# A change to a kernel

A Trainium2 kernel in raw Bass. Each change is traced through the code before it is run; then its result is given, and at the end why.

## The inputs

From the reference program:

~~~python
D_MODEL = 1024
BATCH = 1
SEQ = 256
DEPTH = 2
GRID_W = 64
CTX_LEN = 256
ROPE_THETA = 10000.0
NORM_EPS = 1e-6
NEG_INF = -1e30
BLOCK = 128
WINDOW = 128
A_HEADS = 8
A_KV_HEADS = 2
A_HEAD_DIM = 64
B_HEADS = 4
B_QK_DIM = 64
B_V_DIM = 2 * B_QK_DIM
A_Q_W = A_HEADS * A_HEAD_DIM
A_KV_W = A_KV_HEADS * A_HEAD_DIM
B_QK_W = B_HEADS * 2 * B_QK_DIM
B_V_W = B_HEADS * B_V_DIM
AB_Q_W = A_Q_W + B_QK_W
AB_IN_W = AB_Q_W + 2 * A_KV_W + B_QK_W + B_V_W
AB_OUT_W = A_Q_W + B_V_W
C_HEADS = 16
C_Q_LORA = 384
C_KV_LORA = 256
C_NOPE = 64
C_ROPE = 32
C_V = 64
C_IN_W = C_Q_LORA + C_KV_LORA + C_ROPE
C_OUT_W = C_HEADS * C_V
FFN_HIDDEN = ((8 * D_MODEL + 3 * 256 - 1) // (3 * 256)) * 256
N_EVEN = (DEPTH + 1) // 2
N_ODD = DEPTH // 2
F32 = jnp.float32
DEPTH_2 = 1
HGRN_HEADS = 4
HGRN_DK = 128
HGRN_DV = 128
HGRN_WIDTH = HGRN_HEADS * HGRN_DK
HGRN_CHUNK = 64
SGU_GROUPS = 4
SGU_CHUNK = 128
SGU_WIDTH = 512
SGU_GROUP_DIM = SGU_WIDTH // SGU_GROUPS
N_EXPERTS = 16
EXPERT_FF = 2048
def setup_inputs(seed=0):
    out = dict(first_inputs(seed))
    for name, value in second_inputs(seed + 1).items():
        if name != "x":
            out[name + "_2"] = value
    return out
def setup_inputs(seed=0):
    import zlib
    import numpy as np
    out = dict(_drawn_inputs(seed))
    spreads = {}
    factors = {'ab_sink': 8.0,
     'diff_lambda': 2.82,
     'diff_subln_g': 2.972,
     'mla_q_norm_g': 8.0,
     'mla_kv_norm_g': 3.647,
     'ctx_2': 6.524,
     'c_ctx_2': 8.0,
     'ada_b_2': 2.875,
     'norm_mix_w_2': 3.489,
     'norm_ffn_w_2': 3.742,
     'hgrn_lb_logits_2': 8.0,
     'hgrn_norm_w_2': 8.0,
     'sgu_norm_w_2': 6.056,
     'sgu_b_2': 6.521}
    for name, (base, spread) in spreads.items():
        noise = np.random.default_rng([zlib.crc32(name.encode()), seed]).standard_normal(out[name].shape)
        drawn = base * np.exp(spread * noise) if base else spread * noise
        out[name] = jnp.asarray(drawn.astype(out[name].dtype))
    for name, factor in factors.items():
        out[name] = (out[name] * factor).astype(out[name].dtype)
    return out
~~~

## The kernel

This version passes the check below. Parts that the changes do not touch are left out, as marked.

~~~python
import math
from contextlib import ExitStack
import concourse.bass as bass
import numpy as np
from concourse import mybir
ALU = mybir.AluOpType
ACT = mybir.ActivationFunctionType
F32 = mybir.dt.float32
U8 = mybir.dt.uint8
AX_X = mybir.AxisListType.X
P = 128
D = 1024
KD = D // P
# ... lines 14 to 20 stand in the diff
NEG = -1e30
WINDOW = 128
AH, AKV, DH = 8, 2, 64
BH, BV = 4, 128
FFN = ((8 * D + 3 * 256 - 1) // (3 * 256)) * 256
KF = FFN // P
# ... lines 27 to 32 left out
NE, EF, CAP = 16, 2048, 32
LEVELS = [64, 32, 16, 8, 4, 2, 1]
SLOTS = 6
SLOT = 4096
BANKS = 8
# ... lines 38 to 56 left out
def tables():
# ... lines 58 to 63 left out
    def rope(dim):
# ... lines 65 to 67 left out
        row = (t // GRID_W).astype(np.float32)[:, None] * inv
# ... lines 69 to 72 left out
        for half in (0, 2 * q):
# ... lines 74 to 113 left out
class Signal:
    def __init__(self, sem):
        self.sem, self.planned = sem, 0
    def plan(self, n):
        base = self.planned
        self.planned += n
        return base
def build(nc, A, tab_f, tab_m, vrows, out):
    es = ExitStack()
    with es:
        def sb(name, shape, dt=F32):
            return es.enter_context(nc.sbuf_tensor(name, shape, dt))
        def sem(name):
            return es.enter_context(nc.semaphore(name))
        ring = sb("ring", [P, SLOTS, SLOT])
        X = sb("X", [P, KD, T2])
# ... lines 130 to 134 left out
        MOD = sb("MOD", [P, 3, 48, 2])
        AMP = sb("AMP", [P, 3, 2, KD, 2])
        GATE = sb("GATE", [P, 2, 2, KD, 2])
        RS = sb("RS", [P, T2])
        SC = sb("SC", [P, KD, 2, 32])
# ... lines 140 to 142 left out
        LB = sb("LB", [P, 6, 8])
        SGS = sb("SGS", [P, 16])
        RTR = sb("RTR", [P, 72])
        ps = es.enter_context(nc.psum_tensor("ps", [P, BANKS, 512], F32))
# ... lines 147 to 149 left out
        def vec(name, i=0, n=1):
            return VEC[:, VT[name] + i:VT[name] + i + n]
        ident, ones = ft("ident"), ft("ones")
        def ar(off, *dims):
            n = int(np.prod(dims))
            a = AR[:, off:off + n]
            if len(dims) == 1:
                return a
            names = "abc"[:len(dims)]
            return a.rearrange(f"p ({' '.join(names)}) -> p {' '.join(names)}", **dict(zip(names, dims)))
        small_loaded = sem("small_loaded")
        slot_loaded = [sem(f"slot_loaded{i}") for i in range(SLOTS)]
        weights_used = sem("weights_used")
        bank_full = [sem(f"bank_full{i}") for i in range(BANKS)]
# ... lines 164 to 192 left out
        squares_ready = [Signal(sem(f"squares_ready_{n}")) for n in ("x", "ctx")]
        folded = [Signal(sem(f"folded_{n}")) for n in ("x", "ctx")]
        rstd_ready = [Signal(sem(f"rstd_ready_{n}")) for n in ("x", "ctx")]
        scaled_ready = [Signal(sem(f"scaled_ready_{n}")) for n in ("x", "ctx")]
# ... lines 197 to 202 stand in the diff
        probs_ready = Signal(sem("probs_ready"))
        o_ready = Signal(sem("o_ready"))
        lat_ready = Signal(sem("lat_ready"))
        logf_ready = Signal(sem("logf_ready"))
        jobs, job_at = [], {}
        def job(label, *dmas):
            job_at[label] = len(jobs)
            jobs.append(dmas)
        def rows(w, r0, r1, c0, c1):
            k, n = (r1 - r0) // P, c1 - c0
            return (lambda s: ring[:, s, 0:k * n].rearrange("p (k n) -> p k n", k=k),
                    w[r0:r1, c0:c1].rearrange("(k p) n -> p k n", p=P))
        def runs(w, r0, r1):
# ... lines 216 to 226 stand in the diff
                def dst(half):
# ... lines 228 to 235 stand in the diff
        def ab_out_jobs(name, which):
            for i in which:
                job((name, i), rows(A["ab_w_out"][0], 0, D, i * 512, (i + 1) * 512))
        ada_jobs(0, range(4))
        ab_in_job(0)
        ab_in_job(1)
        ada_jobs(0, range(4, 6))
# ... lines 243 to 253 stand in the diff
        job("mla_q", rows(mw, 0, D, 0, QL))
        job("mla_kv", rows(mw, 0, D, QL, QL + KVL + ROPE))
# ... lines 256 to 262 stand in the diff
        for i in range(11):
            c = [512, 1024, 1536, 0, 2048, 2560, 3072, 3584, 4096, 4608, 5120][i]
            job(("in2", i), rows(A["w_in_2"][0], 0, D, c, c + 512))
        job("branch_a", rows(A["w_branch_a_2"][0], 0, 512, 0, D))
        job("branch_b", rows(A["w_branch_b_2"][0], 0, 512, 0, D))
        for i in range(2):
            job(("out2", i), rows(A["w_out_2"][0], 0, D, i * 512, (i + 1) * 512))
        for e in range(NE):
            for i in range(8):
                w = A[("expert_w_gate_2", "expert_w_up_2")[i // 4]][0, e]
# ... lines 273 to 276 left out
        loaded_at = []
# ... lines 278 to 282 left out
        def take(pe, key, fixed=False):
            b = BANKS - 1 if fixed else sum(n for n in takes[:TURN]) % TURN
            use = takes[b]
            takes[b] += 1
            place[key] = (b, use + 1)
            if use:
                pe.wait_ge(bank_free[b], use)
            return b
        def mm(out_, lhsT, rhs, start, stop, full=None):
            m = nc.tensor.matmul(out_, lhsT=lhsT, rhs=rhs, start=start, stop=stop)
            if full is not None:
                m.then_inc(bank_full[full], 1)
            elif owed[0]:
                m.then_inc(weights_used, 1)
                owed[0] -= 1
            return m
        def weights(pe, label):
            j = job_at[label]
            pe.wait_ge(slot_loaded[j % SLOTS], loaded_at[j])
            return ring[:, j % SLOTS, :]
        def used():
            owed[0] += 1
            assert owed[0] == 1
        def full_of(eng, key):
            b, use = place[key]
            eng.wait_ge(bank_full[b], use)
            return b
        def freed(eng, key):
            b, use = place[key]
            eng.wait_ge(bank_free[b], use)
        def pe_dense(pe, key, w, col, H_, T, K=KD, M=P, pre=None):
            b = take(pe, key)
            for k in range(K):
                if pre is not None:
                    pre.ready(pe, k)
                mm(ps[0:M, b, 0:T], w[:, k, col:col + M], H_[:, k, 0:T], k == 0, k == K - 1,
                   b if k == K - 1 else None)
        class Chain:
            def __init__(self, eng, own):
                self.eng, self.own, self.n = eng, own, 0
            def step(self, ins):
                self.n += 1
                ins.then_inc(self.own, 1)
                self.eng.wait_ge(self.own, self.n)
            def mark(self, ins, sig, value):
                s = sig.sem if isinstance(sig, Signal) else sig
                ins.then_inc(s, 1)
                self.eng.wait_ge(s, value)
            def free(self, ins, key):
                b, use = place[key]
                ins.then_inc(bank_free[b], 1)
                self.eng.wait_ge(bank_free[b], use)
        V = nc.vector
        S = nc.scalar
# ... lines 337 to 342 left out
        def pe_vectors(pe):
            pe.wait_ge(small_loaded, SMALL)
            for i in range(3):
                b = take(pe, ("vec", i))
                nc.tensor.transpose(ps[:, b, 0:P], VROW[:, i, :], ident).then_inc(bank_full[b], 1)
        def dve_vectors(c):
# ... lines 349 to 351 left out
                c.free(V.tensor_copy(VEC[:, i * P:(i + 1) * P], ps[:, b, 0:P]), ("vec", i))
            V.tensor_scalar(LAM[:, 4:5], vec("subln"), 1.0 - LAM_INIT, None, ALU.mult).then_inc(vec_ready, 1)
        def act_cond(c):
            c.eng.wait_ge(vec_ready, 1)
            for i, n in enumerate(("c", "c_ctx", "c_2", "c_ctx_2")):
                ins = S.activation(SC[:, :, i // 2, i % 2], vec(n, 0, 8), ACT.Silu)
                if i < 3:
                    c.step(ins)
            ins.then_inc(cond_ready, 1)
            smooth_table()
        def dve_small(c):
# ... lines 363 to 367 left out
            lo = [LB[:, i, :].rearrange("p (d h) -> p d h", d=2) for i in range(6)]
# ... lines 369 to 376 left out
        def dve_lam(c):
# ... lines 378 to 380 left out
            c.step(V.tensor_tensor(LB[:, 3, :], LB[:, 1, :], LB[:, 2, :], ALU.add))
            c.step(V.reciprocal(LB[:, 4, :], LB[:, 3, :]))
# ... lines 383 to 390 stand in the diff
                take(pe, ("ada", l, g), fixed=True)
            b = place[("ada", l, g)][0]
            w = weights(pe, ("ada", l, n)).rearrange("p (k n) -> p k n", k=2)
            for kk in range(2):
                k = 2 * i + kk
                for j in range(4):
                    mm(ps[32 * j:32 * j + 32, b, :], SC[:, k, l // 2, :], w[:, kk, j * 512:(j + 1) * 512],
                       k == 0, k == 7, b if k == 7 and j == 3 else None)
            used()
        def pe_ada_turn(pe, l, g):
# ... lines 401 to 415 stand in the diff
            dst = MOD[:, l, 16 * g:16 * g + 16, :].rearrange("p (j i) s -> p j i s", j=4)
            c.free(V.tensor_copy(dst, src), ("adaT", l, g))
        def dve_mods(c, l, lo=0, hi=6):
            n = 8 * (hi - lo)
            bias = vec(f"ada_b{l}", 8 * lo, n).unsqueeze(2).broadcast_to([P, n, 2])
            c.step(V.tensor_tensor(MOD[:, l, 8 * lo:8 * hi, :], MOD[:, l, 8 * lo:8 * hi, :], bias, ALU.add))
            for w in range(2):
                if lo <= 3 * w + 1 < hi:
                    g = vec("norm_g", (l * 4 + 2 * w) * 8, 8) if l < 2 else vec(("norm_mix", "norm_ffn")[w], 0, 8)
                    c.step(V.scalar_tensor_tensor(out=AMP[:, l, w, :, :], in0=MOD[:, l, 24 * w + 8:24 * w + 16, :],
                                                  scalar=1.0, in1=g.unsqueeze(2).broadcast_to([P, 8, 2]),
                                                  op0=ALU.add, op1=ALU.mult))
                if l < 2 and lo <= 3 * w + 2 < hi:
                    g = vec("norm_g", (l * 4 + 2 * w + 1) * 8, 8).unsqueeze(2).broadcast_to([P, 8, 2])
                    c.step(V.tensor_tensor(GATE[:, l, w, :, :], MOD[:, l, 24 * w + 16:24 * w + 24, :], g, ALU.mult))
        def pe_adaln0(pe):
            pe.wait_ge(cond_ready, 1)
            for n in range(4):
                pe_ada_job(pe, 0, n)
            pe_ada_turn(pe, 0, 0)
        def dve_adaln0(c):
# ... lines 437 to 452 stand in the diff
                b = take(pe, (name, n))
                for a in range(2):
                    for t in range(2):
                        m = nc.tensor.transpose(ps[:, b, a * TX + t * P:a * TX + (t + 1) * P],
                                                stage[:, t0 + t, (2 * n + a) * P:(2 * n + a + 1) * P], ident)
                m.then_inc(bank_full[b], 1)
        def dve_load(c, name, half):
            for n in range(4):
                b = full_of(c.eng, (name, n))
                c.free(V.tensor_copy(X[:, 2 * n:2 * n + 2, HALF[half]], ps[:, b, :].rearrange("p (a t) -> p a t", a=2)),
# ... lines 463 to 472 left out
        class Pre:
# ... lines 474 to 487 left out
            def act_shift(self, c):
                for k in range(KD):
                    c.eng.wait_ge(scaled_ready[self.half].sem, self.sc + k + 1)
                    c.mark(S.activation(H[:, k, self.t], H[:, k, self.t], ACT.Identity,
                                        bias=MOD[:, self.l, 24 * self.w + k, self.half:self.half + 1]),
# ... lines 493 to 518 left out
        class Post:
            def __init__(self, name, l, w, half, Y, acc):
                self.name, self.l, self.w, self.half, self.t, self.Y = name, l, w, half, HALF[half], Y
                self.ACC, self.SQ = ar(acc, TX), (ar(acc + TX, TX), ar(acc + 2 * TX, TX))
                self.sq = squares_ready[half].plan(KD)
                self.fold = folded[half].plan(KD - 1)
                self.rs = rstd_ready[half].plan(1)
                self.x = x_ready[half].plan(KD)
            def act_chunk(self, c, k):
                b = full_of(c.eng, (self.name, k))
                if k >= 3:
                    c.eng.wait_ge(folded[self.half].sem, self.fold + k - 2)
                c.mark(S.activation(self.SQ[(k - 1) % 2] if k else self.ACC, ps[:, b, 0:TX], ACT.Square),
                       squares_ready[self.half], self.sq + k + 1)
                c.free(S.activation(self.Y(k), ps[:, b, 0:TX], ACT.Copy,
                                    scale=GATE[:, self.l, self.w, k, self.half:self.half + 1]), (self.name, k))
            def act_rs(self, c):
                act_rstd(c, ("sum", self.name), rstd_ready[self.half], self.rs, D, TX, RS[:, self.t])
            def pe(self, pe):
                b = take(pe, ("sum", self.name))
                pe.wait_ge(folded[self.half].sem, self.fold + KD - 1)
                mm(ps[:, b, 0:TX], ones, self.ACC, True, True, b)
            def dve_chunk(self, c, k):
                if k:
                    c.eng.wait_ge(squares_ready[self.half].sem, self.sq + k + 1)
                    c.mark(V.tensor_tensor(self.ACC, self.ACC, self.SQ[(k - 1) % 2], ALU.add), folded[self.half],
                           self.fold + k)
            def dve_add(self, c, k):
                if k == 0:
                    c.eng.wait_ge(rstd_ready[self.half].sem, self.rs + 1)
                freed(c.eng, (self.name, k))
                c.step(V.tensor_tensor(self.Y(k), self.Y(k), RS[:, self.t], ALU.mult))
                c.mark(V.tensor_tensor(X[:, k, self.t], X[:, k, self.t], self.Y(k), ALU.add), x_ready[self.half],
                       self.x + k + 1)
        def act_norms(c, post, pre):
            post.act_rs(c)
            pre.act(c, lambda e, k: e.wait_ge(x_ready[post.half].sem, post.x + k + 1))
# ... lines 556 to 562 left out
        PR = ar(12288, 2, 2, 512)
        PT = ar(14336, 2, 4, P)
# ... lines 565 to 568 left out
        class Attention:
# ... lines 570 to 578 left out
            def pe(self, pe):
                n = len(self.units)
                given = 0
                for i, u in enumerate(self.units):
# ... lines 583 to 590 left out
                    m.then_inc(bank_full[b], 1)
# ... lines 592 to 601 left out
            def dve_stats(self, c, i):
# ... lines 603 to 610 left out
                if u.sink is not None:
                    c.step(V.tensor_scalar(st[:, 0:1], st[:, 0:1], u.scale, u.sink, ALU.mult, ALU.max))
                    ins = V.tensor_scalar(st[:, 2:3], st[:, 0:1], -1.0, None, ALU.mult)
                else:
                    ins = V.tensor_scalar(st[:, 2:2 + n], st[:, 0:n], -u.scale, None, ALU.mult)
# ... lines 616 to 628 left out
            def act(self, c):
# ... lines 630 to 632 left out
                for i, u in enumerate(self.units):
# ... lines 634 to 636 left out
                    dst = PT[:, i % 2, 0:u.nk // P, :].rearrange("p a b -> p (a b)")
# ... lines 638 to 641 left out
            def dve_probs(self, c, i):
# ... lines 643 to 651 left out
                ins = V.tensor_scalar(p0, p0, st[:, 3:4], None, ALU.mult)
                if n == 2:
                    c.step(ins)
                    c.step(V.tensor_tensor(st[:, 4:5], st[:, 4:5], LAM[:, 6:7], ALU.mult))
                    ins = V.scalar_tensor_tensor(out=p0, in0=PR[:, i % 2, 1, 0:u.nk], scalar=st[:, 4:5], in1=p0,
# ... lines 657 to 673 left out
                    self.dve_beside(c, i)
                self.dve_out(c, n - 1)
        HID = ar(0, KF, T2)
# ... lines 677 to 685 stand in the diff
                        if pre is not None and g + j == 0:
                            pre.ready(pe, k)
                        mm(ps[:, b, j * TX:(j + 1) * TX], w[:, k, g * 256 + j * P:g * 256 + (j + 1) * P],
                           H[:, k, HALF[s]], k == 0, k == KD - 1, b if j and k == KD - 1 else None)
            if s == 0:
                used()
        def act_w13(c, l, i, s, n, prior):
            b = full_of(c.eng, ("g", l, i, s))
            if prior is not None:
                freed(c.eng, ("u", l) + prior)
            c.free(S.activation(TG[:, n % 2, :], ps[:, b, :], ACT.Silu), ("g", l, i, s))
        def dve_w13(c, l, i, s, n):
            freed(c.eng, ("g", l, i, s))
            b = full_of(c.eng, ("u", l, i, s))
# ... lines 700 to 710 stand in the diff
        FFN0 = []
        for i in range(NW + KD + LAG):
            if i >= LAG:
                FFN0.append((0, i - LAG))
            if i < NW + KD:
                FFN0.append((1, i))
# ... lines 717 to 726 stand in the diff
                    pre0f[0].pe(pe)
                if (s, i) == (0, NW + KD - LAG):
                    post0f[1].pe(pe)
                if (s, i) == (0, NW + KD - LAG + 1):
                    pre1a[1].pe(pe)
        def act_ffn0(c):
            for s, i in FFN0:
                if i < NW:
# ... lines 735 to 738 left out
                else:
                    post0f[s].act_chunk(c, i - NW)
                if (s, i) == (1, NW + KD - 1):
                    act_norms(c, post0f[1], pre1a[1])
            post0f[0].act_rs(c)
            pre1a[0].act_squares(c, lambda e, k: e.wait_ge(x_ready[0].sem, post0f[0].x + k + 1))
# ... lines 745 to 764 stand in the diff
                    pre2a[1].pe(pe)
        def act_ffn1(c):
            for i in range(NW):
                act_w13(c, 1, i, 0, i, (i - 2, 0) if i >= 2 else None)
            smooth_table()
            for n in range(KD):
                post1f.act_chunk(c, n)
                if n == 1:
                    pre2a[1].act_squares(c, lambda e, k: freed(e, ("ctx2", k // 2)))
                if n == 4:
                    pre2a[1].act_rs(c)
# ... lines 776 to 784 stand in the diff
                    for k in range(1, KD):
                        pre2a[1].dve_fold(c, k)
                if n == 4:
                    pre2a[1].dve_scale(c)
        QK = ar(0, 14, T2)
# ... lines 790 to 847 left out
        def dve_item(c, s, n):
            if ITEMS[n][0] == "qk" and ITEMS[n][3] == 4:
                b = full_of(c.eng, ("qk", s, 4))
                for g in range(2):
                    for h in range(2):
                        ins = V.tensor_copy(QK[64 * h:64 * h + 64, 4 + g, HALF[s]], ps[64 * g:64 * g + 64, b, 0:TX])
# ... lines 854 to 876 left out
        def dve_rope(c, i, dst, key, tmp, cos, sin, rows=P):
# ... lines 878 to 940 left out
        def dve_beside_ctx(c, i):
            if i in AB_BESIDE:
                dve_item(c, 0, AB_BESIDE[i])
            if i in (15, 20):
                dve_ada_rows(c, 0, 1 if i == 15 else 2)
            if i in (17, 22):
                dve_ada_turned(c, 0, 1 if i == 17 else 2)
            if i == 22:
# ... lines 949 to 955 stand in the diff
                    pe.wait_ge(o_ready.sem, sub_o[1] + BH)
                    for qc in (2, 3):
                        freed(pe, ("o", ("a", AH - 1, qc)))
                pe_out_chunk(pe, "yc", "ab_out_ctx", n, lambda k: H[:, k, TX:T2])
            pe_subln_beside(pe, 0, i)
        def act_beside_x(c, i):
            if i % 2 and i < 16:
# ... lines 963 to 969 stand in the diff
        def pe_ab_out(pe):
            pe.wait_ge(o_ready.sem, sub_o[0] + BH)
            for qc in range(2):
                freed(pe, ("o", ("a", AH - 1, qc)))
            for n in range(KD):
                pe_out_chunk(pe, "y0", "ab_out", n, lambda k: H[:, k, 0:TX])
                if n == 0:
                    post0a[1].pe(pe)
# ... lines 978 to 1103 left out
        mla_units = []
# ... lines 1105 to 1113 left out
        BC = [ar(7168, HH, T2), ar(9216, HH, T2)]
        E_, QE, KE = ar(11264, HH, TX), ar(12288, HH, TX), ar(13312, HH, TX)
# ... lines 1116 to 1138 left out
        def act_hgrn_in(c):
# ... lines 1140 to 1154 left out
            for d in range(2):
# ... lines 1156 to 1158 left out
                for h in range(HH):
                    end = BC[d][:, h, T2 - 1:T2] if d == 0 else BC[d][:, h, TX:TX + 1]
                    ins = S.activation(E_[:, h, :], BC[d][:, h, TX:T2], ACT.Exp, scale=-1.0, bias=end)
                    c.mark(ins, left_ready, 4 * d + h + 1)
        def dve_hgrn_in(c):
# ... lines 1164 to 1170 left out
            for d in range(2):
                for h in range(HH):
                    c.eng.wait_ge(logf_ready.sem, 4 * d + h + 1)
                    c.step(V.tensor_scalar(FG[d][:, h, :], FG[d][:, h, :], -1.0, 1.0, ALU.mult, ALU.add))
                    for half in range(2):
# ... lines 1176 to 1178 left out
                        ins = V.tensor_tensor_scan(v, one, v, 0.0, ALU.mult, ALU.add)
                        (c.mark(ins, sums_ready, 4 * d + h + 1) if half else c.step(ins))
            for d in range(2):
# ... lines 1182 to 1185 left out
                for t in range(2):
                    b = full_of(c.eng, ("kwt", d, t))
                    dst = BC[d][:, :, TX + t * P:TX + (t + 1) * P]
# ... lines 1189 to 1191 left out
        def pe_hgrn_state(pe):
            for d in range(2):
                pe.wait_ge(kw_ready, d + 1)
                for t in range(2):
# ... lines 1196 to 1198 left out
                    m.then_inc(bank_full[b], 1)
# ... lines 1200 to 1242 left out
        def act_hgrn_scores(c):
            def raw_copies(n):
                for name, j, _, dst in beside(n):
                    b = full_of(c.eng, (name, j))
                    src = ps[:, b, 0:TX] if name != "sv" else ps[:, b, :].rearrange("p (a t) -> p a t", a=2)
# ... lines 1248 to 1254 left out
            for d in range(2):
                c.eng.wait_ge(qk_ready, len(LEV) + 1 + d)
                ins = S.activation(E_[:], BC[d][:, :, 0:TX], ACT.Exp)
                c.mark(ins, decay_ready, len(LEV) + 1 + d)
        def dve_hgrn_scores(c):
            def exponents(n):
# ... lines 1261 to 1263 left out
                at = s - 1 if d == 0 else s
# ... lines 1265 to 1293 left out
            for g in range(2):
                b = full_of(c.eng, ("o2", g))
                ins = V.tensor_copy(O2[:, 2 * g:2 * g + 2, :], ps[:, b, :].rearrange("p (a t) -> p a t", a=2))
# ... lines 1297 to 1313 left out
        def pe_gates(pe):
# ... lines 1315 to 1330 left out
            m.then_inc(bank_full[b], 1)
# ... lines 1332 to 1370 left out
        def dve_gates(c):
# ... lines 1372 to 1380 left out
            for t in range(2):
# ... lines 1382 to 1385 left out
                ins = V.reduce_sum(SGS[:, 4 * t:4 * t + 4],
# ... lines 1387 to 1421 left out
        YE = ar(9216, 4, D)
        AFT, LEFT, HIT = ar(9216, TX), ar(9472, TX), ar(9728, TX)
        OVER, EVEN, TOP = ar(9984, TX), ar(10240, TX), ar(10496, 4, 8)
        PLACE, CNT = ar(10528, 4, 8), ar(10560, 8)
        DIAG = ar(10752, KD, P)
# ... lines 1427 to 1447 left out
        def pe_route(pe, pre):
# ... lines 1449 to 1452 left out
            def tokens(t, g):
# ... lines 1454 to 1456 left out
                m.then_inc(bank_full[b], 1)
# ... lines 1458 to 1462 left out
            m.then_inc(bank_full[b], 1)
# ... lines 1464 to 1470 left out
            m.then_inc(bank_full[b], 1)
# ... lines 1472 to 1475 left out
            m.then_inc(bank_full[b], 1)
# ... lines 1477 to 1487 left out
        def dve_route(c):
# ... lines 1489 to 1504 left out
            src = aff
            for i in range(4):
                c.step(V.max(TOP[0:NE, i, :], src))
                if i < 3:
# ... lines 1509 to 1512 left out
                    src = left
            at = PLACE[0:NE, :, :]
# ... lines 1515 to 1533 left out
            for lo, hi in ((0, 4), (4, NE)):
                for t in range(2):
                    p3 = PICK[:, t, :].rearrange("p (e s) -> p e s", e=NE)[:, lo:hi, :]
                    ins = V.tensor_tensor(p3, ft("slot").unsqueeze(1).broadcast_to([P, hi - lo, CAP]),
# ... lines 1538 to 1540 left out
            for t in range(2):
                p3 = PICK[:, t, :].rearrange("p (e s) -> p e s", e=NE)
                g3 = PICKG[:, t, :].rearrange("p (e s) -> p e s", e=NE)
                ins = V.tensor_tensor(g3, p3, aff3[:, t, :].unsqueeze(2).broadcast_to([P, NE, CAP]), ALU.mult)
                (c.mark(ins, pick_ready, 3) if t else c.step(ins))
            for half in range(2):
                ins = V.tensor_tensor(DIAG[:, 4 * half:4 * half + 4, :], ident.unsqueeze(1).broadcast_to([P, 4, P]),
                                      MOD[:, 2, 40 + 4 * half:44 + 4 * half, 0:1].broadcast_to([P, 4, P]), ALU.mult)
                c.mark(ins, amp_ready, half + 1)
        def pe_first_expert(pe):
# ... lines 1551 to 1553 left out
            for h in range(2):
# ... lines 1555 to 1560 left out
                m.then_inc(bank_full[b], 1)
            for t in range(2):
                for g in range(2):
# ... lines 1564 to 1566 left out
                    m.then_inc(bank_full[b], 1)
# ... lines 1568 to 1599 left out
        def pe_experts(pe):
            for e in range(NE):
# ... lines 1602 to 1622 left out
                m.then_inc(bank_full[b], 1)
# ... lines 1624 to 1647 left out
        def dve_experts(c):
            for e in range(NE):
# ... lines 1650 to 1663 left out
                for t in range(4):
                    ins = V.tensor_tensor(YE[32 * q:32 * q + 32, g, t * TX:(t + 1) * TX], ps[32 * t:32 * t + 32, b, 0:TX],
# ... lines 1666 to 1679 left out
        def dve_final(c):
            for t in range(2):
                for h in range(2):
                    b = full_of(c.eng, ("comb", 3, t, h))
                    xt = XT[:, t, h * 512:(h + 1) * 512]
                    c.free(V.tensor_tensor(xt, xt, ps[:, b, :], ALU.add), ("comb", 3, t, h))
# ... lines 1686 to 1688 left out
            for t in range(2):
                c.eng.wait_ge(rstd_ready[0].sem, fin_rs + t + 1)
                c.mark(V.scalar_tensor_tensor(out=OUT[:, t, :].rearrange("p (a n) -> p a n", a=4),
                                              in0=XT[:, t, :].rearrange("p (a n) -> p a n", a=4),
# ... lines 1693 to 1699 stand in the diff
        for s in (1, 0):
# ... lines 1701 to 1714 stand in the diff
        pre2a = [Pre(("pre2a", s), 2, 0, s, (10240, 12288)[s]) for s in range(2)]
        h_sq, h_rs, og_o = squares_ready[0].plan(2), rstd_ready[0].plan(2), o_ready.plan(4)
        pre2f = Pre("pre2f", 2, 1, 0, 13312)
# ... lines 1718 to 1725 left out
        def _(pe):
# ... lines 1727 to 1735 left out
            freed(pe, ("qk", 1, 4))
            attn_ctx.pe(pe)
            pe.wait_ge(roped.sem, rope_base + len(ROPED))
# ... lines 1739 to 1745 stand in the diff
            pe.wait_ge(roped.sem, qrope + 8)
            for h in range(CH):
                freed(pe, ("km", h))
# ... lines 1749 to 1751 left out
            attn1.pe(pe)
# ... lines 1753 to 1768 left out
        def _(sp):
            sp.dma_start(VROW, vrows).then_inc(small_loaded, 16)
            sp.dma_start(FTAB[:, 0:FT_FIRST], tab_f[:, 0:FT_FIRST]).then_inc(small_loaded, 16)
            sp.dma_start(XIN[:, 2:4, :], A["ctx"][0].rearrange("(t p) n -> p t n", p=P)).then_inc(ctx0_loaded, 16)
            sp.dma_start(XIN[:, 0:2, :], A["x"][0].rearrange("(t p) n -> p t n", p=P)).then_inc(x_loaded, 16)
            for j, dmas in enumerate(jobs):
# ... lines 1775 to 1777 left out
                if j >= SLOTS:
                    sp.wait_ge(weights_used, j - SLOTS + 1)
                for dst, src in dmas:
                    sp.dma_start(dst(s), src).then_inc(slot_loaded[s], 16)
# ... lines 1782 to 1786 left out
        def _(pool):
            pool.dma_start(LV.rearrange("p a b -> p (a b)"), A["diff_lambda"].rearrange("l a b -> l (a b)")
                           .broadcast_to([P, 256])).then_inc(side_loaded, 16)
            pool.dma_start(SINK[:], A["ab_sink"][0:1, :].broadcast_to([P, AH])).then_inc(side_loaded, 16)
            pool.dma_start(MASKF, tab_m).then_inc(side_loaded, 16)
            pool.wait_ge(x_ready[0].sem, post1a.x + KD)
            pool.dma_start(CTX2, A["ctx_2"][0].rearrange("(t p) n -> p t n", p=P)).then_inc(ctx_loaded, 16)
            for g in range(2):
                freed(pool, ("o2", g))
            pool.dma_start(WS, A["sgu_w_2"][0].rearrange("g t s -> t g s")).then_inc(late_loaded, 16)
            pool.dma_start(SGN, A["sgu_norm_w_2"][0:1, :].broadcast_to([P, 512])).then_inc(late_loaded, 16)
            pool.dma_start(RW, A["router_w_2"][0].rearrange("(k p) e -> p k e", p=P)).then_inc(late_loaded, 16)
            pool.dma_start(SGB[0:1, :], A["sgu_b_2"].rearrange("l g t -> l (g t)")).then_inc(late_loaded, 16)
# ... lines 1800 to 1838 left out
        def _(dve):
# ... lines 1840 to 1851 left out
            dve_lam(c)
            dve_ab_in(c)
# ... lines 1854 to 1868 stand in the diff
            dve_ffn1(c)
            dve_norms(c, post1f, pre2a[0])
# ... lines 1871 to 1901 left out
~~~

## The check

Each version is built for the chip and then run in the instruction-level simulator with its race detector on. The run must end, and the outputs must be finite and agree with the reference within bounds. A version can fail by a data race, a semaphore race, a deadlock, NaN or inf, wrong values, a read of memory that it has not written, or a refusal by the build. The simulator fills memory that was never written with NaN and refuses most reads of bytes that still belong to an earlier tile.

## Change 1, to the kernel above

~~~diff
--- before.py
+++ after.py
@@ -14,7 +14,7 @@
 TX = 256
 T2 = 2 * TX
 HALF = (slice(0, TX), slice(TX, T2))
-LAG = 3
+LAG = 2
 GRID_W = 64
 THETA = 10000.0
 EPS = 1e-6
@@ -197,6 +197,7 @@
         h_ready = [Signal(sem(f"h_ready_{n}")) for n in ("x", "ctx")]
         x_ready = [Signal(sem(f"x_ready_{n}")) for n in ("x", "ctx")]
         sub_squares = Signal(sem("sub_squares"))
+        row_done = Signal(sem("row_done"))
         sub_rstd = Signal(sem("sub_rstd"))
         roped = Signal(sem("roped"))
         stat_ready = Signal(sem("stat_ready"))
@@ -216,11 +217,14 @@
             k, n = (r1 - r0) // P, w.shape[-1]
             return (lambda s: ring[:, s, 0:k * n].rearrange("p (k n) -> p k n", k=k),
                     w[r0:r1, :].rearrange("(p k) n -> p k n", p=P))
-        def ada_jobs(l, which=range(12)):
-            w = A["ada_w_2"][0] if l == 2 else A["ada_w"][l]
+        def ada_jobs(l, which):
+            w = A["ada_w"][l]
             for i in which:
                 g, k = i // 4, 2 * (i % 4)
                 job(("ada", l, i), rows(w, k * P, (k + 2) * P, g * 2048, (g + 1) * 2048))
+        def row_job(l, n):
+            w = A["ada_w"][1] if l == 1 else A["ada_w_2"][0]
+            job(("row", l, n), rows(w, n % 2 * 512, (n % 2 + 1) * 512, n // 2 * 1024, (n // 2 + 1) * 1024))
         def ffn_jobs(l):
             w13, w2 = A["ffn_w13"][l], A["ffn_w2"][l]
             for i in range(KF // 2):
@@ -228,8 +232,11 @@
                     return lambda s: ring[:, s, :].rearrange("p (k g n) -> p k g n", k=KD, g=2)[:, :, half, :]
                 job(("w13", l, i), *((dst(h), w13[:, h * FFN + i * 256:h * FFN + (i + 1) * 256]
                                       .rearrange("(k p) n -> p k n", p=P)) for h in range(2)))
+                row_job(l + 1, i)
             for n in range(KD):
                 job(("w2", l, n), rows(w2, 0, FFN, n * P, (n + 1) * P))
+                if n == 0:
+                    row_job(l + 1, 11)
         AB_COLS = [(0, 512), (512, 1024), (1024, 1280), (1280, 1792), (1792, 2304)]
         def ab_in_job(i):
             job(("ab_in", i), rows(A["ab_w_in"][0], 0, D, *AB_COLS[i]))
@@ -243,11 +250,7 @@
         for i in range(2, 5):
             ab_in_job(i)
         ada_jobs(0, range(6, 12))
-        ada_jobs(1, range(4))
-        ab_out_jobs("ab_out_ctx", (0,))
-        ada_jobs(1, range(4, 8))
-        ab_out_jobs("ab_out_ctx", (1,))
-        ada_jobs(1, range(8, 12))
+        ab_out_jobs("ab_out_ctx", range(2))
         ab_out_jobs("ab_out", range(2))
         ffn_jobs(0)
         mw = A["mla_w_in"][0]
@@ -256,7 +259,6 @@
         for i in range(2):
             job(("wq_b", i), rows(A["mla_wq_b"][0], 0, QL, i * 768, (i + 1) * 768))
         job("wkv_b", rows(A["mla_wkv_b"][0], 0, KVL, 0, 2048))
-        ada_jobs(2)
         for i in range(2):
             job(("mla_out", i), rows(A["mla_w_out"][0], 0, D, i * 512, (i + 1) * 512))
         ffn_jobs(1)
@@ -383,8 +385,6 @@
             c.step(V.tensor_tensor(LB[:, 0, :], LB[:, 1, :], LB[:, 4, :], ALU.mult))
             c.step(V.tensor_scalar(LB[:, 5, :], LB[:, 0, :], -1.0, 1.0, ALU.mult, ALU.add))
         ADA = ar(9728, 2, 512)
-        def ada_row(l, g, i):
-            return X[:, i // 2, TX + (i % 2) * P:TX + (i % 2 + 1) * P] if l == 2 else ADA[:, g % 2, i * P:(i + 1) * P]
         def pe_ada_job(pe, l, n):
             g, i = n // 4, n % 4
             if i == 0:
@@ -401,15 +401,11 @@
             b = take(pe, ("adaT", l, g))
             freed(pe, ("ada", l, g))
             for i in range(4):
-                m = nc.tensor.transpose(ps[:, b, i * P:(i + 1) * P], ada_row(l, g, i), ident)
+                m = nc.tensor.transpose(ps[:, b, i * P:(i + 1) * P], ADA[:, g % 2, i * P:(i + 1) * P], ident)
             m.then_inc(bank_full[b], 1)
         def dve_ada_rows(c, l, g):
             b = full_of(c.eng, ("ada", l, g))
-            if l == 2:
-                ins = V.tensor_copy(X[:, 0:2, TX:T2], ps[:, b, :].rearrange("p (a t) -> p a t", a=2))
-            else:
-                ins = V.tensor_copy(ADA[:, g % 2, :], ps[:, b, :])
-            c.free(ins, ("ada", l, g))
+            c.free(V.tensor_copy(ADA[:, g % 2, :], ps[:, b, :]), ("ada", l, g))
         def dve_ada_turned(c, l, g):
             b = full_of(c.eng, ("adaT", l, g))
             src = ps[:, b, :].rearrange("p (i j s) -> p j i s", i=4, j=4)[:, :, :, 0:2]
@@ -437,16 +433,64 @@
             dve_ada_rows(c, 0, 0)
             dve_ada_turned(c, 0, 0)
             dve_mods(c, 0, 0, 2)
-        def pe_ada_beside(pe, l, i):
-            if i in (8, 16, 24):
-                pe_ada_turn(pe, l, i // 8 - 1)
-            if i % 2 == 0 and i < 24:
-                pe_ada_job(pe, l, i // 2)
-        def dve_ada_beside(c, l, i):
-            if i in (7, 15, 23):
-                dve_ada_rows(c, l, i // 8)
-            if i in (9, 17, 25):
-                dve_ada_turned(c, l, i // 8 - 1)
+        def row_acc(l, n):
+            both = n < 4
+            at = 13056 if l == 2 else 13312 if both else 13824
+            return ar(at, 2 if both else 1, 1024)
+        def dve_row_job(c, l, n):
+            if n % 2 == 0 and n:
+                dve_row_copy(c, l, n // 2 - 1)
+            if n % 2 == 1 and n > 1:
+                dve_row_turned(c, l, n // 2 - 1)
+            j = job_at[("row", l, n)]
+            c.eng.wait_ge(slot_loaded[j % SLOTS], loaded_at[j])
+            w = ring[:, j % SLOTS, :].rearrange("p (k n) -> p k n", k=4)
+            acc = row_acc(l, n)
+            conds = 2 if n < 4 else 1
+            for kk in range(4):
+                for cond in range(conds):
+                    by = SC[:, 4 * (n % 2) + kk, l // 2, cond:cond + 1]
+                    if n % 2 + kk == 0:
+                        ins = V.tensor_scalar(acc[:, cond, :], w[:, kk, :], by, None, ALU.mult)
+                    else:
+                        ins = V.scalar_tensor_tensor(out=acc[:, cond, :], in0=w[:, kk, :], scalar=by, in1=acc[:, cond, :],
+                                                     op0=ALU.mult, op1=ALU.add)
+                    if kk == 3 and cond == conds - 1:
+                        c.mark(ins, row_done, 12 * (l - 1) + n + 1)
+                    else:
+                        c.step(ins)
+        def pe_row_job(pe, l, n):
+            if n < 12:
+                pe.wait_ge(row_done.sem, 12 * (l - 1) + n + 1)
+                used()
+            if n % 2 == 1:
+                b = take(pe, ("rows", l, n // 2))
+                acc = row_acc(l, n)
+                conds = 2 if n < 4 else 1
+                for half in range(2):
+                    for cond in range(conds):
+                        j = 32 * (2 * half + cond)
+                        mm(ps[j:j + 32, b, :], ones[:, 0:32], acc[:, cond, half * 512:(half + 1) * 512], True, True,
+                           b if half and cond == conds - 1 else None)
+            elif n:
+                b = take(pe, ("rowsT", l, n // 2 - 1))
+                freed(pe, ("rows", l, n // 2 - 1))
+                for i in range(4):
+                    m = nc.tensor.transpose(ps[:, b, i * P:(i + 1) * P], RS[:, i * P:(i + 1) * P], ident)
+                m.then_inc(bank_full[b], 1)
+        def dve_row_copy(c, l, g):
+            b = full_of(c.eng, ("rows", l, g))
+            if g < 2:
+                c.free(V.tensor_copy(RS[:], ps[:, b, :]), ("rows", l, g))
+            else:
+                c.step(V.tensor_copy(RS[0:32, :], ps[0:32, b, :]))
+                c.free(V.tensor_copy(RS[64:96, :], ps[64:96, b, :]), ("rows", l, g))
+        def dve_row_turned(c, l, g):
+            b = full_of(c.eng, ("rowsT", l, g))
+            conds = 2 if g < 2 else 1
+            src = ps[:, b, :].rearrange("p (i h c s) -> p h i c s", i=4, h=2, c=2)[:, :, :, 0:conds, 0]
+            dst = MOD[:, l, 8 * g:8 * g + 8, 0:conds].rearrange("p (h i) c -> p h i c", h=2)
+            c.free(V.tensor_copy(dst, src), ("rowsT", l, g))
         def pe_load(pe, name, stage, t0, loaded):
             pe.wait_ge(loaded, 16)
             for n in range(4):
@@ -677,9 +721,11 @@
         TG = ar(11264, 2, 512)
         def hid(l):
             return HID if l == 0 else ar(0, KF, TX)
-        def pe_w13(pe, l, i, s, pre=None):
+        def pe_w13(pe, l, i, s, pre=None, row=None):
             w = weights(pe, ("w13", l, i)).rearrange("p (k n) -> p k n", k=KD)
             for g, name in enumerate("gu"):
+                if g and row is not None:
+                    pe_row_job(pe, l + 1, row)
                 b = take(pe, (name, l, i, s))
                 for j in range(2):
                     for k in range(KD):
@@ -700,11 +746,15 @@
             dst = hid(l)[:, 2 * i:2 * i + 2, HALF[s]]
             c.free(V.tensor_tensor(dst, TG[:, n % 2, :].rearrange("p (a t) -> p a t", a=2),
                                    ps[:, b, :].rearrange("p (a t) -> p a t", a=2), ALU.mult), ("u", l, i, s))
-        def pe_w2(pe, l, n, s, name):
+        def pe_w2(pe, l, n, s, name, row=None):
             w = weights(pe, ("w2", l, n))[:, 0:KF * P].rearrange("p (k n) -> p k n", k=KF)
             if n == 0:
                 freed(pe, ("u", l, KF // 2 - 1, s))
-            pe_dense(pe, (name, n), w, 0, hid(l)[:, :, HALF[s]], TX, K=KF)
+            b = take(pe, (name, n))
+            for k in range(KF):
+                mm(ps[:, b, 0:TX], w[:, k, :], hid(l)[:, k, HALF[s]], k == 0, k == KF - 1, b if k == KF - 1 else None)
+                if k == KF // 2 and row is not None and row <= 12:
+                    pe_row_job(pe, l + 1, row)
             if s == 0:
                 used()
         NW = KF // 2
@@ -717,10 +767,11 @@
         GATED = [(i, s) for s, i in FFN0 if i < NW]
         def pe_ffn0(pe):
             for s, i in FFN0:
+                row = i - LAG if s == 1 and i >= LAG else None
                 if i < NW:
-                    pe_w13(pe, 0, i, s, pre0f[s] if i == 0 else None)
+                    pe_w13(pe, 0, i, s, pre0f[s] if i == 0 else None, row)
                 else:
-                    pe_w2(pe, 0, i - NW, s, post0f[s].name)
+                    pe_w2(pe, 0, i - NW, s, post0f[s].name, row)
                 if (s, i) == (1, 0):
                     post0a[0].pe(pe)
                 if (s, i) == (1, 1):
@@ -745,20 +796,29 @@
             act_mla_kv(c, 1)
             pre1a[0].act_rs(c)
             pre1a[0].act_shift(c)
+        def dve_rows_beside(c, l, n):
+            if 0 <= n < 12:
+                dve_row_job(c, l, n)
+            if n == 12:
+                dve_row_copy(c, l, 5)
+            if n == 13:
+                dve_row_turned(c, l, 5)
+                dve_mods(c, l)
         def dve_ffn0(c):
             for s, i in FFN0:
                 if i < NW:
                     dve_w13(c, 0, i, s, GATED.index((i, s)))
                 else:
                     post0f[s].dve_chunk(c, i - NW)
+                dve_rows_beside(c, 1, i - 1 if s == 1 else -1)
                 if (s, i) == (1, NW + KD - 1):
                     dve_norms(c, post0f[1], pre1a[1])
             dve_norms(c, post0f[0], pre1a[0])
         def pe_ffn1(pe):
             for i in range(NW):
-                pe_w13(pe, 1, i, 0, pre1f if i == 0 else None)
+                pe_w13(pe, 1, i, 0, pre1f if i == 0 else None, i - 1 if i else None)
             for n in range(KD):
-                pe_w2(pe, 1, n, 0, post1f.name)
+                pe_w2(pe, 1, n, 0, post1f.name, NW + n - 1)
                 if n == 0:
                     pe_load(pe, "ctx2", CTX2, 0, ctx_loaded)
                 if n == 3:
@@ -776,9 +836,13 @@
                     pre2a[1].act_shift(c)
         def dve_ffn1(c):
             for i in range(NW):
+                dve_rows_beside(c, 2, i)
                 dve_w13(c, 1, i, 0, i)
+            dve_rows_beside(c, 2, NW)
             for n in range(KD):
                 post1f.dve_chunk(c, n)
+                if n in (1, 2):
+                    dve_rows_beside(c, 2, NW + n)
                 if n == 0:
                     dve_load(c, "ctx2", 1)
                 if n == 1:
@@ -949,7 +1013,6 @@
                 dve_mods(c, 0, 2, 6)
             dve_subln_beside(c, 1, i)
         def pe_beside_x(pe, i):
-            pe_ada_beside(pe, 1, i)
             if i % 2 and i < 16:
                 n = i // 2
                 if n == 0:
@@ -963,7 +1026,6 @@
                 post0a[1].act_chunk(c, i // 2)
             act_subln_beside(c, 0, i)
         def dve_beside_x(c, i):
-            dve_ada_beside(c, 1, i)
             if i % 2 and i < 16:
                 post0a[1].dve_chunk(c, i // 2)
             dve_subln_beside(c, 0, i)
@@ -1693,7 +1755,6 @@
                                               scalar=RST[:, 4 + t:5 + t], in1=FWR, op0=ALU.mult, op1=ALU.mult),
                        fin_ready, t + 1)
         QUERIES = (0, 1, 2, 3, 6, 7, 8, 9)
-        y0x = ar(13312, KD, TX)
         y1, yg = ar(8192, KD, TX), ar(5632, KD, TX)
         pre0a = [Pre(("pre0a", s), 0, 0, s, (12288, 11264)[s]) for s in range(2)]
         sub_sq, sub_rs, sub_o = {}, {}, {}
@@ -1701,14 +1762,13 @@
             sub_sq[s], sub_rs[s], sub_o[s] = sub_squares.plan(4), sub_rstd.plan(4), o_ready.plan(4)
         attn_ctx = Attention(ab_units(1), pe_beside_ctx, act_beside_ctx, dve_beside_ctx)
         attn_x = Attention(ab_units(0), pe_beside_x, act_beside_x, dve_beside_x)
-        post0a = [Post("y0", 0, 0, 0, lambda k: y0x[:, k, :], 12288),
+        post0a = [Post("y0", 0, 0, 0, lambda k: QK[:, QUERIES[k], 0:TX], 12288),
                   Post("yc", 0, 0, 1, lambda k: QK[:, QUERIES[k], TX:T2], 11264)]
         pre0f = [Pre(("pre0f", s), 0, 1, s, (12288, 11264)[s]) for s in range(2)]
         post0f = [Post(("ffn0", s), 0, 1, s, lambda k, s=s: H[:, k, HALF[s]], (12288, 13056)[s]) for s in range(2)]
         pre1a = [Pre(("pre1a", s), 1, 0, s, (12288, 13056)[s]) for s in range(2)]
         lat_rs, krope, qrope = rstd_ready[0].plan(2), roped.plan(1), roped.plan(8)
-        attn1 = Attention(mla_units, lambda pe, i: pe_ada_beside(pe, 2, i), lambda c, i: None,
-                          lambda c, i: dve_ada_beside(c, 2, i))
+        attn1 = Attention(mla_units, lambda pe, i: None, lambda c, i: None, lambda c, i: None)
         post1a = Post("y1", 1, 0, 0, lambda k: y1[:, k, :], 10240)
         pre1f = Pre("pre1f", 1, 1, 0, 10240)
         post1f = Post("ffn1", 1, 1, 0, lambda k: yg[:, k, :], 10240)
@@ -1739,7 +1799,6 @@
             for t in range(2):
                 freed(pe, ("vb", 0, t))
             attn_x.pe(pe)
-            pe_ada_beside(pe, 1, 24)
             pe_ab_out(pe)
             pe_ffn0(pe)
             pe_mla_in(pe)
@@ -1854,15 +1913,12 @@
             attn_ctx.dve(c)
             attn_x.dve(c)
             dve_norms(c, post0a[1], pre0f[1])
-            dve_ada_beside(c, 1, 25)
-            dve_mods(c, 1)
             for k in range(KD):
                 post0a[0].dve_chunk(c, k)
             dve_norms(c, post0a[0], pre0f[0])
             dve_ffn0(c)
             dve_mla_in(c)
             attn1.dve(c)
-            dve_mods(c, 2)
             for k in range(KD):
                 post1a.dve_chunk(c, k)
             dve_norms(c, post1a, pre1f)
~~~

### Trace

1. The hunks in order.
- `LAG` goes from 3 to 2.
- Semaphore `row_done` is added.
- `ada_jobs` keeps only layer 0. `row_job(l, n)` adds [512 x 1024] blocks, interleaved with the `w13` and `w2` jobs of the layer before.
- The old ada jobs for layers 1 and 2 go.
- `ada_row` and its borrowed X rows go, and `dve_ada_rows` uses only ADA.
- `pe_ada_beside` and `dve_ada_beside` are replaced by `row_acc`, `dve_row_job`, `pe_row_job`, `dve_row_copy` and `dve_row_turned`. These touch the ring slots, AR 13056 to 15360, RS, rotating PSUM banks and MOD.
- `pe_w13` and `pe_w2` take `row`; `pe_w2` unrolls `pe_dense`.
- Both FFN drivers call the row work.
- The attention hooks lose the ada calls, `y0x` becomes `QK[:, QUERIES[k], 0:TX]`, and the two late `dve_mods` calls move into `dve_rows_beside`.

2. Job order against use order in layer 0. FFN = 2816, so KF = 22 and NW = 11. The jobs run w13 0, row 0, w13 1, row 1, ..., w13 10, row 10, w2 0, row 11, w2 1 to w2 7. PE at outer trip 2 runs (0,0) and calls `used()`. The first g matmul of (1,2) pays that debt, then row 0 calls `used()`. Trip 12 gives w13 10 then row 10; trip 13 gives w2 0 then row 11; trip 14 gives w2 1, with row 12 only transposing. The orders agree. In an even row the u matmuls (or the remaining w2 matmuls) pay the debt, and in an odd row the first ones-matmul does, so `assert owed[0] == 1` holds.

3. Does the six-slot ring starve at LAG = 2? (1,i) needs relative job 2i, which waits for jobs up to 2i-6, which is w13 i-3. That one is released in trip i-1. At the end, w2 7 is relative job 30 and needs job 24 (w2 1), released in trip 14 while w2 7 is first needed in trip 18. DVE row i-1 is job 2i-1 and needs job 2i-7, row i-4, already released. No stall.

4. Can SP overwrite a slot that DVE still reads? DVE marks `row_done` on its last read, PE does `pe.wait_ge(row_done.sem, 12 * (l - 1) + n + 1)`, and only a later matmul increments `weights_used`. The values are 1 to 12 for layer 1 and 13 to 24 for layer 2. DVE is the only producer, so the chain is ordered.

5. Do PE and DVE wait on each other? In ffn0, DVE finishes row i-2 after item (1,i-1), and PE asks for it inside (1,i). DVE row n even copies rows n/2-1, which PE produced at row n-1 in the same item. Row 3 turns rowsT 0, made at PE row 2. The tail: PE row 11 in (1,13), DVE copy 5 after (1,13), PE row 12 in (1,14), DVE turn 5 after (1,14). The chain advances. In ffn1, DVE row i precedes `dve_w13(i)` and PE needs row i-1 inside w13 i. Copy 5 falls at n=1, after PE's row 11 in w2 1, and turn 5 at n=2, after row 12 in w2 2. No cycle there either.

6. With LAG = 2, `(0, NW + KD - LAG)` is (0,17) in trip 19, after (1,18) in trip 18, so `post0f[1].pe` follows all eight chunks. `pre1a[1].pe` follows (0,18), which exists. While ACT sits in `act_norms`, PE holds the banks of chunks 6 and 7 and two sums. `pre0f[0].pe` runs after (1,1), ahead of (0,0), which needs it.

7. Accumulator reuse. The next pair begins with an even row, whose `dve_row_copy` waits on the bank the ones-matmuls filled. The Trainium skill's TensorE page has matmuls completing in program order, so all reads of `acc` are finished. In layer 1, acc 13312 to 15360 is last read in PE row 3, at (1,5), and post0f[1] scratch 13056 to 13824 starts at (1,11). The later acc is 13824 to 14848, disjoint from that. In layer 2 acc starts at 13056, above post1f scratch (10240 to 11008) and TG (11264 to 12288). The placement of CTX2 is in a left-out line.

8. RS as staging. DVE overwrites it at the copy of g+1, after the turn of g waited for the transposes. ACT next writes RS after a sum bank that PE fills later than row 12. Ordered.

9. The new y0 home overlaps HID (0 to 11264). `dve_norms(c, post0a[0], pre0f[0])` finishes with Y before `dve_ffn0` writes HID on the same engine with completion waits. ACT writes Y after a y0 bank, behind every query matmul of the attention. This closes.

10. Layout. Feature 1024g + 512h + 128i + p sits in RS row 32(2h+c), and its transpose lands at column 128i + 32(2h+c). `(i h c s)` with s = 32 recovers it, and `8 * g + (h i)` is the right chunk. The 32-row outputs start at 0, 32, 64 and 96, legal quadrants. For g >= 2 the rows 32 to 63 and 96 to 127 of RS are old, but hold written, finite values from g = 1.

11. Which MOD elements get written? `conds = 2 if g < 2 else 1` and `dst = MOD[:, l, 8 * g:8 * g + 8, 0:conds]`. For g = 0 and 1, chunks 0 to 15 receive both conditions. For g = 2 to 5, chunks 16 to 47 receive condition 0 only. The removed `dve_ada_turned` calls had written both conditions of all 48 chunks for layers 1 and 2. So `MOD[:, 1, 16:48, 1]` and `MOD[:, 2, 16:48, 1]` lose their only printed writer.

12. Does anything read them? After g = 5 is turned, `dve_mods(c, l)` runs with lo=0, hi=6, so n = 48. Its first instruction is `V.tensor_tensor(MOD[:, l, 8 * lo:8 * hi, :], MOD[:, l, 8 * lo:8 * hi, :], bias, ALU.add)`, whose input covers both conditions: 96 elements per partition, 32 of them never written. The w = 1 AMP and both GATE instructions of layer 1 read them again. MOD is its own `nc.sbuf_tensor`, so no alias fills it. A memset in a left-out line would, but the earlier version wrote all of MOD and had no use for one, and the diff adds none.

13. Do these NaNs reach the result? Half 1 of layers 1 and 2 uses only the first norm, chunks 0 to 15, and DIAG takes condition 0. The output would probably be finite; the fault is the read itself, on every schedule.

14. Weighing. Ring order, slot counts, signals, banks and layout all close. The certain fault is the first `dve_mods(c, 1)` after item (1,14), taking 32 never-written columns of MOD. It should be reported as a read of unwritten memory. The same event could be labelled as NaN on the way, and a pass remains possible if MOD is cleared in an unseen line.

Verdict before the run: it reads memory that it has not written, or goes out of bounds (chance of passing: 17 in 100).

### Result

The version read memory that it had not written, or went out of bounds.

~~~text
RuntimeError: Attempt to read data for sbuf tensor MOD (id: 13) accessed memory that's partially uninitialized
~~~

## Trying a fix

Steps 11 and 12 found this fault: tensor MOD in the message is "partially uninitialized" because condition 1 of chunks 16 to 47 has no writer, while `dve_mods(c, l)` reads all 96 elements. The repair limits those reads to condition 0, for layers 1 and 2 alike.

~~~diff
--- before.py
+++ after.py
@@ -412,17 +412,20 @@
             dst = MOD[:, l, 16 * g:16 * g + 16, :].rearrange("p (j i) s -> p j i s", j=4)
             c.free(V.tensor_copy(dst, src), ("adaT", l, g))
-        def dve_mods(c, l, lo=0, hi=6):
+        def dve_mods(c, l, lo=0, hi=6, conds=2):
             n = 8 * (hi - lo)
-            bias = vec(f"ada_b{l}", 8 * lo, n).unsqueeze(2).broadcast_to([P, n, 2])
-            c.step(V.tensor_tensor(MOD[:, l, 8 * lo:8 * hi, :], MOD[:, l, 8 * lo:8 * hi, :], bias, ALU.add))
+            bias = vec(f"ada_b{l}", 8 * lo, n).unsqueeze(2).broadcast_to([P, n, conds])
+            mods = MOD[:, l, 8 * lo:8 * hi, 0:conds]
+            c.step(V.tensor_tensor(mods, mods, bias, ALU.add))
             for w in range(2):
                 if lo <= 3 * w + 1 < hi:
                     g = vec("norm_g", (l * 4 + 2 * w) * 8, 8) if l < 2 else vec(("norm_mix", "norm_ffn")[w], 0, 8)
-                    c.step(V.scalar_tensor_tensor(out=AMP[:, l, w, :, :], in0=MOD[:, l, 24 * w + 8:24 * w + 16, :],
-                                                  scalar=1.0, in1=g.unsqueeze(2).broadcast_to([P, 8, 2]),
+                    c.step(V.scalar_tensor_tensor(out=AMP[:, l, w, :, 0:conds],
+                                                  in0=MOD[:, l, 24 * w + 8:24 * w + 16, 0:conds],
+                                                  scalar=1.0, in1=g.unsqueeze(2).broadcast_to([P, 8, conds]),
                                                   op0=ALU.add, op1=ALU.mult))
                 if l < 2 and lo <= 3 * w + 2 < hi:
-                    g = vec("norm_g", (l * 4 + 2 * w + 1) * 8, 8).unsqueeze(2).broadcast_to([P, 8, 2])
-                    c.step(V.tensor_tensor(GATE[:, l, w, :, :], MOD[:, l, 24 * w + 16:24 * w + 24, :], g, ALU.mult))
+                    g = vec("norm_g", (l * 4 + 2 * w + 1) * 8, 8).unsqueeze(2).broadcast_to([P, 8, conds])
+                    c.step(V.tensor_tensor(GATE[:, l, w, :, 0:conds],
+                                           MOD[:, l, 24 * w + 16:24 * w + 24, 0:conds], g, ALU.mult))
         def pe_adaln0(pe):
             pe.wait_ge(cond_ready, 1)
@@ -804,5 +807,6 @@
             if n == 13:
                 dve_row_turned(c, l, 5)
-                dve_mods(c, l)
+                dve_mods(c, l, 0, 2)
+                dve_mods(c, l, 2, 6, 1)
         def dve_ffn0(c):
             for s, i in FFN0:
~~~

The first call covers chunks 0 to 15 with both conditions, the second chunks 16 to 47 with condition 0, so every element read was written and each bias is added once. Half 1 of layers 1 and 2 needs only the first norm. The risk is a left-out line that reads both conditions of AMP or GATE, or a placement fault in layer 2, such as CTX2 over the accumulator, which the first stop hid. Chance of passing: 82 in 100.

The patched version passed the check.

The pass confirms that condition 0 suffices for chunks 16 to 47: no read of the unwritten columns was refused and the outputs agree with the reference. It does not show behaviour on a chip, where the patched version was not run. The patch cures the fault and keeps the change whole. It splits one call into two and adds no wait between engines. The forecast's doubts about left-out readers and CTX2 did not come true.

## Why change 1 failed

The deciding rule is the check's: a version can fail by a read of memory that it has not written, here the input of a `V.tensor_tensor`. Before the change `dve_ada_turned` wrote both conditions of every chunk, which protected the default `lo=0, hi=6`.

On a chip only stale values would enter elementwise results in condition 1 columns. The printed users of half 1 in layers 1 and 2 take chunks 0 to 15. So only the checker objects, by the code; a chip was not run.

The trace in hindsight. The verdict before the run was right, and steps 11 and 12 decided it. The open doubt in steps 12 and 14, a clearing of MOD in an unseen line, is settled: none covered all these elements. Step 13's guess of harmless values was not run in the failing version, but the patched version, with the same columns unwritten, supports it. Step 7 left CTX2's placement to a left-out line; the later pass shows no fault there.

To carry over. When a producer is narrowed to fewer columns or conditions, recount the extents of every reader after it, including those reached through default arguments such as `lo=0, hi=6`, even where the extra results are never used.
